# A change to a kernel

A Trainium2 kernel in raw Bass. Each change is traced through the code before it is run; then its result is given, and at the end why.

## The inputs

From the reference program:

~~~python
D_MODEL = 1024
BATCH = 1
SEQ = 256
DEPTH = 1
N_HEADS = 8
HEAD_DIM = 128
ATTN_WIDTH = N_HEADS * HEAD_DIM
ROPE_THETA = 10000.0
IDX_HEADS = 8
IDX_DIM = 64
IDX_TOPK_MAX = 256
Q_BLOCK = 32
SGU_GROUPS = 8
SGU_WIDTH = 1024
SGU_GROUP_DIM = SGU_WIDTH // SGU_GROUPS
CHUNK = 128
N_GROUPS = 4
EXPERTS_PER_GROUP = 8
N_EXPERTS = N_GROUPS * EXPERTS_PER_GROUP
TOP_K_INNER = 2
D_EXPERT = 256
NORM_EPS = 1e-6
SPLIT_SIZES = (ATTN_WIDTH, ATTN_WIDTH, ATTN_WIDTH,
               IDX_HEADS * IDX_DIM, IDX_DIM, IDX_HEADS,
               SGU_WIDTH, SGU_WIDTH,
               D_MODEL, D_MODEL)
D_IN_PROJ = sum(SPLIT_SIZES)
HEAD_DIM_2 = 64
A_HEADS = 4
B_HEADS = 4
C_HEADS = 8
C_KV_HEADS = 2
A_W = A_HEADS * HEAD_DIM_2
B_W = B_HEADS * HEAD_DIM_2
C_QW = C_HEADS * HEAD_DIM_2
C_KVW = C_KV_HEADS * HEAD_DIM_2
N_BRANCH = 3
IN_SIZES = (A_W, A_W, A_W, B_W, B_W, B_W, B_HEADS, C_QW, C_KVW, C_KVW, D_MODEL, D_MODEL, D_MODEL)
IN_COLS = sum(IN_SIZES)
MOBA_BLOCK = 256
def setup_inputs(seed=0):
    out = dict(first_inputs(seed))
    for name, value in second_inputs(seed + 1).items():
        if name != "x":
            out[name + "_2"] = value
    return out
def setup_inputs(seed=0):
    import zlib
    import numpy as np
    out = dict(_drawn_inputs(seed))
    spreads = {}
    factors = {'sgu_norm_g': 2.796,
     'b_router_group': 4.862,
     'b_router_expert': 3.831,
     'ln1_2': 2.712,
     'sinks_2': 5.041,
     'conv_b_2': 3.824,
     'ln2_2': 3.273}
    for name, (base, spread) in spreads.items():
        noise = np.random.default_rng([zlib.crc32(name.encode()), seed]).standard_normal(out[name].shape)
        drawn = base * np.exp(spread * noise) if base else spread * noise
        out[name] = __import__('jax').numpy.asarray(drawn.astype(out[name].dtype))
    for name, factor in factors.items():
        out[name] = (out[name] * factor).astype(out[name].dtype)
    return out
~~~

## The kernel

This version passes the check below. Parts that the changes do not touch are left out, as marked.

~~~python
import numpy as np
import concourse.bass as bass
from concourse import mybir
from contextlib import ExitStack
P = 128
S = 256
NT = S // P
D = 1024
KT = D // P
HEADS = 8
IDX_HEADS = 8
IDX_DIM = 64
# ... lines 13 to 15 left out
EXPERTS = 32
FE = 256
BANK = 512
UNIT = 512
STAGES = 2
QUAD = 4
TOPK_ROUNDS = SELECT // 8
POOL_SPLITS = (("pc", 0),)
CAP = P // QUAD
QUADS = EXPERTS // QUAD
# ... lines 26 to 29 left out
WIDTH = {"kiwi": P, "vvf": 388, "qbkc": 384}
# ... lines 31 to 38 left out
VA0, QB0, FB0, QC0, KC0, VC0, GATE0 = 512, 768, 1536, 1540, 2052, 2180, 2308
C_G1, C_SGU, C_LN1, C_LN2, C_CONVB, C_TAP0, C_TAP1, C_TAP2 = 0, 8, 16, 24, 32, 76, 120, 164
# ... lines 41 to 67 left out
    def unit(name, i, fills, dmas=1):
# ... lines 69 to 155 left out
    units_one = len(units)
    for half in range(2):
        steps.append({"op": "split", "unit": units_one, "half": half})
    for half in range(2):
# ... lines 160 to 239 left out
        after = next(n for n, s in enumerate(steps) if (s.get("kind"), s.get("i")) == behind)
# ... lines 241 to 251 left out
    for half in range(2):
# ... lines 253 to 256 left out
    counts, where = {"pj": 0, "at": 0}, {}
# ... lines 258 to 275 left out
def two_blocks(nc, a, out):
# ... lines 277 to 280 left out
    units, units_one, steps, counts, where = schedule()
    ctx = ExitStack()
    with ctx:
# ... lines 284 to 287 left out
        r32 = mybir.dt.float32r
# ... lines 289 to 292 left out
        def at_kib(name, kib, shape, dt=fp32):
            return nc.alloc_sbuf_tensor_at(name, shape, dt, offset=base + int(kib * KIB))
# ... lines 295 to 304 left out
        x_hi = at_kib("x_hi", 104, [P, KT, S], r32)
        x_lo = at_kib("x_lo", 112, [P, KT, S], r32)
# ... lines 307 to 331 left out
        wide_g = at_kib("wide_g", 0, [P, D])
# ... lines 333 to 362 left out
        forget = [v_tok[:, 0, 640:D], v_tok[:, 1, 640:D], qk[:, 13 * S:13 * S + 384], qk[:, 13 * S + 384:16 * S]]
# ... lines 364 to 366 left out
        vec = at_kib("vec", 204, [P, 216])
        small = at_kib("small", 204.875, [P, 288])
        r_row = at_kib("r_row", 206, [P, S])
        w_forget = at_kib("w_forget", 207.125, [P, KT, HEADS_B])
# ... lines 371 to 379 stand in the diff
            return small[:, used[0] - n:used[0]]
        iota32 = cell(CAP)
# ... lines 382 to 390 left out
        npass_i = cell(1).bitcast(i32)
# ... lines 392 to 406 left out
        spread = qk[:, 512:768]
        xg = [qk[:, c:c + D].rearrange("p (k c) -> p k c", k=KT) for c in (768, 2560)]
        silu_g, act_tok = qk[:, 1792:2048], qk[:, 2048:2304]
        act_feat = qk[:, 2304:2560].rearrange("p (f c) -> p f c", f=2)
        y_slots = [qk[:, c:c + D] for c in (768, 2560)]
# ... lines 412 to 415 left out
        ps = ctx.enter_context(nc.psum_tensor("ps", [P, 8, BANK], fp32))
# ... lines 417 to 419 left out
        first_in, first_hi = [sem("first_in0"), sem("first_in1")], sem("first_hi")
        scat0, left_scat, rstd2_ready = sem("scat0"), sem("left_scat"), sem("rstd2_ready")
# ... lines 422 to 432 left out
        bias_out, bias_in, normf_in, lnf_in, out_done = sem("bias_out"), sem("bias_in"), sem("normf_in"), sem("lnf_in"), sem("out_done")
        pj_full, at_full = sem("pj_full"), sem("at_full")
# ... lines 435 to 440 left out
        xf_act, xf_dve = sem("xf_act"), sem("xf_dve")
# ... lines 442 to 454 left out
        up_last_in, down_last_in = sem("up_last_in"), [sem("down_last_in0"), sem("down_last_in1")]
        pick_ready, gate_pick_ready = sem("pick_ready"), sem("gate_pick_ready")
        gather_a, gather_b, spread_full, spread_ready = sem("gather_a"), sem("gather_b"), sem("spread_full"), sem("spread_ready")
        xg_a, xg_b, up_a, up_full = sem("xg_a"), sem("xg_b"), sem("up_a"), sem("up_full")
        silu_ready, act_ready, act_tr, actf_ready = sem("silu_ready"), sem("act_ready"), sem("act_tr"), sem("actf_ready")
        down_a, down_b, y_a, y_b, scattered = sem("down_a"), sem("down_b"), sem("y_a"), sem("y_b"), sem("scattered")
# ... lines 461 to 478 left out
        def pj_wait_free(eng, n):
            if n >= 4:
                eng.wait_ge(pj_free[n % 4], n // 4)
# ... lines 482 to 495 left out
        def norm_bank(i, b):
            if i == 0:
                return (1, 2, 3, 5)[b]
            at = next(n for n, s in enumerate(steps) if s["op"] == "norm" and s["i"] == i)
            after = next(s for s in steps[at:] if s["op"] in ("pj", "ffn"))
            return (after.get("n", 0) + b) % 4
        def wait_split(eng, n, half=1):
            done = [s for s in steps if s["op"] == "split" and (s["unit"], s["half"]) <= (n, half)]
            pool = sum(s["pool"] for s in done)
            first = 2 if n > 0 else half + 1
            eng.wait_ge(lo_ready, first + len(done) - pool)
            if pool:
                eng.wait_ge(pool_lo_ready, pool)
# ... lines 509 to 518 left out
        def split_pair(n):
            if n < units_one:
                return w_hi[:, n % STAGES, :], w_lo[:, n % STAGES, :]
            return ff_pair(n % STAGES)
# ... lines 523 to 526 left out
        def staged3(n, cols=UNIT):
            return staged(n)[:, 0:KT * cols].rearrange("p (k c) -> p k c", c=cols)
        def parts(pair, cols=UNIT):
            return [w[:, 0:KT * UNIT // cols * cols].rearrange("p (k c) -> p k c", c=cols) for w in pair]
        def first_parts(half):
            ks, cols = slice(half * KT // 2, (half + 1) * KT // 2), WIDTH["vvf"]
            hi, lo = parts(split_pair(units_one), cols)
# ... lines 534 to 565 left out
        def expert_up(p, half, j, last=False):
# ... lines 567 to 577 left out
        def expert_down(p, j, last=False):
            if last:
                return down_last[j]
            if p == 0:
                return moe_down[:, j, :, :]
            return (down_odd_a if j < 2 else down_odd_b)[:, j % 2, :, :]
        def out2(h):
            kind, qt, _, half, _, _ = head2(h)
            return slice(half * HD2, half * HD2 + HD2), {"a": qt, "b": qt - 2, "c": qt - 4}[kind]
        @block.sync
        def _(eng):
            w_in = a["w_in"][0].rearrange("(k p) n -> p k n", p=P)
            w_in2 = a["w_in_2"][0].rearrange("(k p) n -> p k n", p=P)
            wa = a["w_branch_a"][0].rearrange("(k p) n -> p k n", p=P)
            wb = a["w_branch_b"][0].rearrange("(k p) n -> p k n", p=P)
# ... lines 593 to 598 stand in the diff
                if name == "kiwi":
                    eng.dma_start(staged3(n, P), w_in[:, :, KI0:KI0 + P]).then_inc(full, 16)
                elif name in first:
                    c = first[name] + i * UNIT
                    eng.dma_start(staged3(n), w_in[:, :, c:c + UNIT]).then_inc(full, 16)
                elif name in ("wa", "wb", "wo", "wo2"):
# ... lines 605 to 615 stand in the diff
                    eng.dma_start(dst[:, :, 256:384], w_in2[:, :, KC0:KC0 + 128]).then_inc(full, 16)
                elif name == "qka":
                    for half in range(2):
                        ks = slice(half * KT // 2, (half + 1) * KT // 2)
                        eng.dma_start(staged3(n)[:, ks, :], w_in2[:, ks, 0:UNIT]).then_inc((second_in, full)[half], 16)
                elif name == "kbvb":
                    eng.dma_start(staged3(n), w_in2[:, :, 1024:1024 + UNIT]).then_inc(full, 16)
                elif name == "qc":
                    dst = staged(n).rearrange("p (k i j c) -> p k i j c", k=KT, j=2, c=HD2)
                    src = w_in2[:, :, QC0:QC0 + UNIT].rearrange("p k (j i c) -> p k j i c", j=2, c=HD2)
                    for j in range(2):
                        for k in range(KT):
                            eng.dma_start(dst[:, k, :, j, :], src[:, k, j, :, :]).then_inc(full, 16)
                elif name == "g2":
                    c = GATE0 + i * UNIT
                    eng.dma_start(staged3(n), w_in2[:, :, c:c + UNIT]).then_inc(full, 16)
                elif name == "pab":
                    dst = staged(n).rearrange("p (k c) -> p k c", c=D)
                    eng.dma_start(dst[:, 0:2, :], a["w_pa_2"][0].rearrange("(k p) n -> p k n", p=P)).then_inc(full, 16)
                    eng.dma_start(dst[:, 2:4, :], a["w_pb_2"][0].rearrange("(k p) n -> p k n", p=P)).then_inc(full, 16)
                elif name == "pc":
                    dst = staged(n).rearrange("p (k c) -> p k c", c=D)
# ... lines 638 to 666 left out
            w_down = a["w_expert_out"][0].rearrange("e (p f) n -> p e f n", p=P)
            low, high = range(0, 2), range(2, 4)
# ... lines 669 to 686 left out
            def load_rest(it0):
                def next_quad(i, p):
                    eng.wait_ge(up_a, i * 2 + 1 + p + it0)
                    load_up(i * 2 + 2 + p, p, 0)
                    eng.wait_ge(up_full, i * 2 + 1 + p + it0)
                    load_up(i * 2 + 1 + p, 1 - p, 1, high if p == 0 else range(QUAD))
                    if p == 1:
                        load_up(i * 2 + 3, 1, 1, low)
                    eng.wait_ge(down_b, i * 2 + 1 + p + it0)
                with eng.Fori(0, QUADS // 2 - 2) as i:
# ... lines 697 to 699 left out
                next_quad(QUADS // 2 - 2, 0)
                load_down(QUADS - 2, 0)
                eng.wait_ge(up_a, QUADS - 2 + it0)
                load_up(QUADS - 2, 0, 1, last=True)
                eng.wait_ge(up_full, QUADS - 2 + it0)
                load_up(QUADS - 1, 1, 0, last=True)
# ... lines 706 to 716 stand in the diff
                if n >= STAGES:
                    wait_split(eng, n - STAGES)
# ... lines 719 to 721 left out
                if (units[n]["name"], units[n]["i"]) == ("v", 1):
                    eng.dma_start(w_forget[:, :, :], w_in2[:, :, FB0:FB0 + HEADS_B]).then_inc(forget_in, 16)
                if (units[n]["name"], units[n]["i"]) == ("ga", 0):
                    eng.wait_ge(rope_parts, 11)
                    eng.wait_ge(at_full, where["score", IDX_HEADS - 1] + 1)
                    load_down(1, 1, range(1, 2))
                if (units[n]["name"], units[n]["i"]) == ("wb", 1):
                    eng.wait_ge(at_full, where["av", HEADS - 1] + 1)
# ... lines 730 to 736 left out
            for half in range(2):
                wait_split(eng, units_one - 2, half)
# ... lines 739 to 741 left out
            for half in range(2):
                wait_split(eng, units_one - 1, half)
                load_up(0, 0, 0, range(2 + half, 3 + half))
            eng.wait_ge(pj_full, units[units_one - 2]["read"])
            load_up(0, 0, 1, low)
            load_down(0, 0, low)
            eng.wait_ge(wo_read, 1)
            load_down(0, 0, high)
            eng.wait_ge(wo_read, 2)
            load_down(1, 1, range(3, 4))
            eng.wait_ge(pj_full, units[units_one - 1]["read"])
            load_up(0, 0, 1, high)
            load_down(1, 1, range(2, 3))
            load_rest(0)
            eng.wait_ge(npass_ready, 1)
# ... lines 757 to 762 stand in the diff
                    eng.wait_ge(down_b, r * QUADS - 1)
                    load_down(0, 0)
                    eng.wait_ge(down_b, r * QUADS)
                    load_up(1, 1, 0)
# ... lines 767 to 773 stand in the diff
                    eng.wait_ge(bias_out, 16)
# ... lines 775 to 784 stand in the diff
                load(n)
            w_up2 = a["w_up_2"][0].rearrange("(k p) (b n) -> b p k n", p=P, b=2)
            w_down2 = a["w_down_2"][0].rearrange("(f p) n -> p f n", p=P)
            def load_ff_up(u, p):
# ... lines 789 to 791 left out
                cols = slice(u * 256, u * 256 + 256) if static else bass.ds(u * 256, 256)
                for b in range(2):
                    dst = ff_stage(p).rearrange("p (k b c) -> p k b c", k=KT, b=2)[:, :, b, :]
                    eng.dma_start(dst, w_up2[b][:, :, cols]).then_inc(ff_up_in[p], 16)
# ... lines 796 to 802 left out
            eng.wait_ge(at_full, where["mt", 3] + 1)
# ... lines 804 to 810 left out
            eng.dma_start(wide_g2, a["ln_f_2"].unsqueeze(0).broadcast_to([P, D])).then_inc(lnf_in, 16)
# ... lines 812 to 824 left out
        def _(eng):
            mm = eng.matmul
            eng.wait_ge(consts_ready, 3)
            def three(out, still, moving, first, last):
# ... lines 829 to 834 stand in the diff
                    coming.pop(0)[1]()
            def by_features(bank, c0, w, c, x=(x_hi, x_lo), f0=0, k0=0, kt=KT):
# ... lines 837 to 841 left out
            def by_tokens(bank, c0, n, t, w, c, x=(x_hi, x_lo), ks=range(KT)):
                for k in ks:
# ... lines 844 to 846 left out
                return last
            def by_rows(bank, w, f, ks):
# ... lines 849 to 855 stand in the diff
            def keys_by_features(bank, w):
                for half in range(2):
                    coming.pop(0)
                for k in range(KT):
                    if k % (KT // 2) == 0:
                        wait_split(eng, 0, k // (KT // 2))
                    eng.wait_ge(xf_act, k + 1)
                    mm(ps[:, bank, 0:S], w[0][:, k, 0:P], x_hi[:, k, :], start=k == 0, stop=False)
                    mm(ps[:, bank, 0:S], w[1][:, k, 0:P], x_hi[:, k, :], start=False, stop=False)
                for k in range(KT):
                    eng.wait_ge(xf_dve, k + 1)
                    last = mm(ps[:, bank, 0:S], w[0][:, k, 0:P], x_lo[:, k, :], start=False, stop=k == KT - 1)
                return last
            def high_parts_first(bank, unit, w):
                for half in range(2):
                    coming.pop(0)
                    eng.wait_ge(hi_ready, hi_count(unit, half))
                    for m in range(2):
                        for k in range(half * KT // 2, (half + 1) * KT // 2):
                            for x in (x_hi, x_lo):
                                mm(ps[:, bank, m * S:(m + 1) * S], w[0][:, k, m * P:(m + 1) * P], x[:, k, :],
                                   start=(m, k) == (0, 0) and x is x_hi, stop=False, skip_group_check=True)
                for half in range(2):
                    wait_split(eng, unit, half)
                    for m in range(2):
                        for k in range(half * KT // 2, (half + 1) * KT // 2):
# ... lines 882 to 890 stand in the diff
                    wait_split(eng, s["unit"])
                elif s["first"] and kind != "qka":
                    for half in range(2):
                        coming.append((half * KT // 2, (lambda half=half: eng.wait_ge(first_hi, half + 1)) if kind == "vvf"
# ... lines 895 to 939 left out
                elif kind in ("wo", "wo2") and i == 0:
                    ahead = 4 if kind == "wo" else 6
                    by_tokens(bank, 0, BANK, 0, w, 0, ks=range(0, ahead))
                    for inner in steps:
                        if inner.get("inside") == (kind, 0):
                            fill_at(inner)
                    last = by_tokens(bank, 0, BANK, 0, w, 0, ks=range(ahead, KT))
# ... lines 947 to 970 stand in the diff
                elif kind == "kbvb":
                    if i == 1:
# ... lines 973 to 986 left out
                last.then_inc(pj_full, 1)
# ... lines 988 to 1133 left out
            def open_banks(t):
                for b in (2 * t, 2 * t + 1):
                    eng.wait_ge(at_free[b], (where["lg", 0] - b) // 4 + 1)
                    mm(ps[:, 4 + b, :], ident[:, :].bitcast(bf16)[:, 0:P], tri[:, :].bitcast(bf16), start=True, stop=True,
                       skip_group_check=True).then_inc(bank_open, 1)
            def route():
                def gather_of(half, t):
                    for kk in range(4):
                        k = 4 * half + kk
                        last = mm(ps[:, half, kk * P:(kk + 1) * P], xs_tok[:, t, k * P:(k + 1) * P],
                                  pick[:, t, :, :].rearrange("p e c -> p (e c)"), start=(t == 0 and kk == 0), stop=(t == 1),
                                  skip_group_check=True)
# ... lines 1146 to 1167 left out
                mm(ps[:, 2, 0:32], tri[:, 0:P], chosen[:, 1, :], start=False, stop=True).then_inc(rank_full, 1)
                for t in range(NT):
                    last = mm(ps[:, 3, 0:32], tri[:, P:S], chosen[:, t, :], start=(t == 0), stop=(t == 1))
                last.then_inc(rank_full, 1)
                eng.wait_ge(pick_ready, 1)
# ... lines 1173 to 1181 stand in the diff
                        eng.wait_ge(xs_ready, t + 1)
                    src = h_tok if i == 2 else xs_tok
                    for k in ks:
                        bank, c = norm_bank(i, k // 2), (k % 2) * S + t * P
                        fills = sum(1 for s in steps[:steps.index(cur)] if s["op"] == "pj" and s["n"] % 4 == bank)
                        if t == 0 and k % 2 == 0 and fills:
                            eng.wait_ge(pj_free[bank], fills)
# ... lines 1189 to 1195 stand in the diff
                eng.wait_ge(y_a, freed)
                eng.wait_ge(y_b, freed)
                for half in range(2):
                    for kk in range(4):
                        k = 4 * half + kk
                        for t in range(NT):
# ... lines 1202 to 1207 stand in the diff
                eng.wait_ge(act_ready, it + 1)
                for half in range(2):
                    if half == 1:
                        if not final:
                            gather(it + 1, it + 1)
                        eng.wait_ge(gate_pick_ready, it + 1)
                        eng.wait_ge(actf_ready, it + 1)
# ... lines 1215 to 1217 left out
                        last.then_inc(spread_full, 1)
                    eng.wait_ge((xg_a, xg_b)[half], it + 1)
                    if half == 0 and not final:
                        eng.wait_ge(moe_in[(0, 4)[p]], it * 32 + (64, 32)[p])
                    elif half == 0:
                        eng.wait_ge(moe_in[1], (r + 1) * (48 * (QUADS - 2) + 64))
# ... lines 1224 to 1227 left out
                    else:
                        eng.wait_ge(moe_in[1], r * (48 * (QUADS - 2) + 64) + (q - p) * 48 + (64, 96)[p])
                        if p == 1:
                            eng.wait_ge(more_in, r * (16 * (QUADS - 2)) + (q - p) * 16 + 32)
                    for kk in range(4):
                        k = 4 * half + kk
                        for j in range(QUAD):
                            last = mm(ps[CAP * j:CAP * (j + 1), 2, :], xg[p][:, k, CAP * j:CAP * (j + 1)],
                                      expert_up(p, half, j, tail)[:, kk, :], start=(k == 0), stop=(k == KT - 1),
                                      skip_group_check=True)
                    last.then_inc((up_a, up_full)[half], 1)
                eng.wait_ge(act_ready, it + 2)
# ... lines 1240 to 1242 left out
                eng.wait_ge(actf_ready, it + 2)
                if not final:
                    eng.wait_ge(xg_b, it + 2)
                if p == 0:
                    eng.wait_ge(moe_in[2], it * 32 + 64)
# ... lines 1248 to 1271 stand in the diff
                eng.wait_ge(spread_ready, it + 1)
                for t in range(NT):
                    for half in range(2):
                        if t == 0:
                            eng.wait_ge((y_a, y_b)[half], it + 2)
# ... lines 1277 to 1283 stand in the diff
                        for p in range(2):
                            quad(r, i * 2 + p, p)
                    eng.wait_ge(npass_ready, 1)
                    eng.reg_load(count, npass_i[0:1, 0:1])
                    quad(r, QUADS - 2, 0, True)
                    quad(r, QUADS - 1, 1, True)
                eng.wait_ge(residual_in, 4)
                count = eng.alloc_register("passes")
# ... lines 1292 to 1297 stand in the diff
                for primed in (ff_conv, ff_down):
                    eng.sem_inc(primed, 1)
# ... lines 1300 to 1303 left out
                def first_up():
                    w = parts(ff_pair(1))
                    eng.wait_ge(ff_lo, 1)
                    wait_read(eng, "at", "ft", 1)
                    for half in range(2):
# ... lines 1309 to 1312 left out
                        for n, m in enumerate((2, 3, 0, 1)):
# ... lines 1314 to 1316 left out
                            for k in range(half * KT // 2, (half + 1) * KT // 2):
                                for b, f in ((0, 0), (0, 1), (1, 0)):
                                    last = mm(ps[:, bank, c0:c0 + S], w[b][:, k, m * P:(m + 1) * P], (f_hi, f_lo)[f][:, k, :],
                                              start=(m % 2, k, b, f) == (0, 0, 0, 0), stop=(k, b) == (KT - 1, 1),
                                              skip_group_check=True)
# ... lines 1322 to 1332 left out
                def down(u, p):
                    eng.wait_ge(ffd_lo, u + 1)
                    eng.wait_ge(ff_act_lo, u + 1)
                    pair = ff_down_pair(u)
                    order = [(m, t, hf) for m in range(2) for t in range(NT) for hf in range(2)]
                    if isinstance(u, int) and u == FFN_UNITS - 1:
                        order = [(m, t, hf) for t in range(NT) for hf in range(2) for m in range(2)]
                    for m, t, hf in order:
                        still = [x[:, p, m, t * P:(t + 1) * P] for x in (act_hi, act_lo)]
                        c = m * D + hf * BANK
                        moving = [x[:, c:c + BANK] for x in pair]
                        for b, f in ((0, 0), (0, 1), (1, 0)):
                            last = mm(ps[:, last_sum(t, hf), :], still[b], moving[f], start=False, stop=False,
                                      skip_group_check=True)
                        if isinstance(u, int) and u == FFN_UNITS - 1 and m == 1:
                            last.then_inc(last_bank, 1)
                    if not isinstance(u, int) or u < FFN_UNITS - 1:
                        last.then_inc(ff_down, 1)
# ... lines 1351 to 1379 left out
        def _(eng):
# ... lines 1381 to 1396 left out
            def norm(i):
                if i == 0:
                    for t in range(NT):
                        squares_of(i, t)
                g0 = (C_G1, None, C_LN1, C_LN2)[i]
                if i == 0:
                    split(0, 0)
# ... lines 1404 to 1413 stand in the diff
                if n == units_one + 1:
                    eng.wait_ge(*((second_in, 16), (loaded[u["stage"]], u["loaded"]))[half])
                if half == 0:
                    if n != units_one + 1:
                        eng.wait_ge(loaded[u["stage"]], u["loaded"])
                    if n >= STAGES:
                        eng.wait_ge(pj_full, units[n - STAGES]["read"])
                cols = slice(half * u["size"] // 2, (half + 1) * u["size"] // 2)
                act(split_pair(n)[0][:, cols], staged(n)[:, cols], ACT.Copy).then_inc(hi_ready, 1)
            def split_first(half):
                eng.wait_ge(first_in[half], 16 * 2)
                if half == 0:
                    eng.wait_ge(forget_in, 16)
                for hi, _, src in first_parts(half):
                    last = act(hi, src, ACT.Copy)
                last.then_inc(first_hi, 1)
            def split_tiles(hi, src, f):
                act(hi[:, f:f + 2, :], src[:, f:f + 2, :], ACT.Copy).then_inc(act_split, 1)
            def evac_pj(s):
# ... lines 1433 to 1452 left out
                elif kind == "g2":
                    dst = (su_tok, sv_tok, ga_tok)[i // 4]
# ... lines 1455 to 1570 left out
            def moe():
# ... lines 1572 to 1586 left out
                passes = eng.value_load(npass_i[0:1, 0:1], min_val=1, max_val=S // CAP)
# ... lines 1588 to 1595 left out
            def ff_split_up(u, p, halves=range(2)):
# ... lines 1597 to 1601 left out
                for half in halves:
                    cols = slice(half * KT * UNIT // 2, (half + 1) * KT * UNIT // 2)
# ... lines 1604 to 1651 left out
            for s in steps:
                if s["op"] == "split":
                    if s["unit"] not in (units_one, units_one + 1):
                        split(s["unit"], s["half"])
                    elif s["unit"] == units_one and s["half"] == 0:
                        split_first(0)
# ... lines 1658 to 1661 left out
                        squares_of(3, 1)
                    else:
                        ff_split_up(1, 1)
# ... lines 1665 to 1671 stand in the diff
                elif s["op"] == "trig":
                    trig()
# ... lines 1674 to 1693 left out
        def _(eng):
            tt, ts, stt = eng.tensor_tensor, eng.tensor_scalar, eng.scalar_tensor_tensor
# ... lines 1696 to 1716 left out
            def norm(i):
                if i != 2:
                    for t in range(0 if i == 0 else 1, NT):
                        norm_tile(i, t)
                if i == 3:
                    return
                g0 = (C_G1, None, C_LN1, C_LN2)[i]
                if i == 0:
# ... lines 1725 to 1738 stand in the diff
                if n == units_one:
                    eng.wait_ge(first_hi, half + 1)
                else:
                    eng.wait_ge(hi_ready, hi_count(n, half))
                if n == units_one:
                    for hi, lo, src in first_parts(half):
                        last = tt(lo, src, hi.bitcast(fp32), ALU.subtract)
                    last.then_inc(lo_ready, 1)
                    return
                hi, lo = split_pair(n)
                tt(lo[:, cols], staged(n)[:, cols], hi[:, cols].bitcast(fp32), ALU.subtract).then_inc(lo_ready, 1)
            splits = [0]
            def split_tiles(lo, src, hi, f):
                splits[0] += 1
                eng.wait_ge(act_split, splits[0])
                tt(lo[:, f:f + 2, :], src[:, f:f + 2, :], hi[:, f:f + 2, :].bitcast(fp32), ALU.subtract).then_inc(dve_split, 1)
            def ff_split_up(u, p, halves=range(2)):
                for half in halves:
                    eng.wait_ge(ff_hi, u * 2 + half + 1)
                    cols = slice(half * KT * UNIT // 2, (half + 1) * KT * UNIT // 2)
                    hi, lo = ff_pair(1 - p)
# ... lines 1760 to 2083 left out
            def sgunorm():
# ... lines 2085 to 2100 left out
                for t in range(NT):
                    ts(sv_tok[:, t, :], sv_tok[:, t, :], mv[:, t, 0:1], rstd[:, t:t + 1], ALU.subtract, ALU.mult).then_inc(sgu_normed, 1)
            def moe():
                def gathered(it, q, p):
                    eng.wait_ge(gate_pick_ready, it)
                    for t in range(NT):
                        last = pick_slots(t, q)
# ... lines 2108 to 2118 stand in the diff
                            gathered(it0 + i * 2 + p + 1, i * 2 + p + 1, 1 - p)
# ... lines 2120 to 2144 stand in the diff
                    hi, lo = ff_down_pair(u)
                    tt(lo, ff_down_stage(p), hi.bitcast(fp32), ALU.subtract).then_inc(ffd_lo, 1)
                def unit(u, p):
                    eng.wait_ge(ff_up, u + 1)
                    for b in range(2):
                        wide = ps[:, 2 * p + b, :].rearrange("p (m t) -> p m t", m=2)
                        tt(wide, wide, r_row[:, :].unsqueeze(1).broadcast_to([P, 2, S]), ALU.mult).then_inc(ff_scaled, 1)
# ... lines 2152 to 2172 left out
                    tt(flat(act_lo), silu_ff[:, p, :], flat(act_hi).bitcast(fp32), ALU.subtract).then_inc(ff_act_lo, 1)
# ... lines 2174 to 2179 left out
                    unit(i * 2, 0)
                    unit(i * 2 + 1, 1)
                unit(FFN_UNITS - 3, 0)
                unit(FFN_UNITS - 2, 1)
                unit(FFN_UNITS - 1, 0)
                eng.wait_ge(lnf_in, 16)
                for b in range(4):
                    eng.wait_ge(last_squares, b + 1)
                    cols = slice(b % 2 * BANK, (b % 2 + 1) * BANK)
                    tt(h_tok[:, b // 2, cols], ps[:, last_sum(b // 2, b % 2), :], wide_g2[:, cols], ALU.mult).then_inc(scaled, 1)
                    if b % 2 == 1:
                        last_norm(b // 2)
            def between_norm():
# ... lines 2193 to 2197 left out
                step(ts(ms, ms, 1.0 / D, EPS, ALU.mult, ALU.add))
# ... lines 2199 to 2395 left out
~~~

## The check

Each version is built for the chip and then run in the instruction-level simulator with its race detector on. The run must end, and the outputs must be finite and agree with the reference within bounds. A version can fail by a data race, a semaphore race, a deadlock, NaN or inf, wrong values, a read of memory that it has not written, or a refusal by the build. The simulator fills memory that was never written with NaN and refuses most reads of bytes that still belong to an earlier tile. The race detector takes semaphore waits and drains, with what follows from them, as order. Queue order serves between TensorE's matmuls and transposes, except in the row-tile case below; on another engine it does not order a compute instruction's write after an earlier compute instruction's read, whatever the distance. It also counts as data races, when nothing orders them, two engines on one PSUM bank and 32-partition quadrant, reads included; two matmuls from different row tiles of one tiling mode into one bank and quadrant; and two Pool instructions in which different Q7 cores both read or both write the same 16 partitions, the cores being counted from each operand's start partition. A wait on an engine's compute instruction covers its earlier compute instructions. Most reads of SBUF or PSUM bytes last written under another tensor's name are refused, padding included.

## Change 1, to the kernel above

~~~diff
--- before.py
+++ after.py
@@ -371,9 +371,11 @@
         first_stage = at_kib("first_stage", 80, [P, KT * UNIT])
         stage2 = at_kib("stage2", 32, [P, STAGES, KT * UNIT])
         w_odd = at_kib("w_odd", 0, [P, STAGES, KT * UNIT], r32)
-        raw_hi = at_kib("raw_hi", 144, [P, KT, S], r32)
-        raw_lo = at_kib("raw_lo", 152, [P, KT, S], r32)
+        raw_hi = [at_kib(f"raw_hi{n}", kib, [P, KT // 2, S], r32) for n, kib in enumerate((176, 144))]
+        raw_lo = [at_kib(f"raw_lo{n}", kib, [P, KT // 2, S], r32) for n, kib in enumerate((180, 148))]
         used = [0]
+        def raw(x, k):
+            return x[k // (KT // 2)][:, k % (KT // 2), :]
         def cell(n):
             used[0] += n
             assert used[0] <= 288
@@ -593,6 +595,11 @@
             wo = a["w_out"][0].rearrange("(k p) n -> p k n", p=P)
             wo2 = a["w_o_2"][0].rearrange("(k p) n -> p k n", p=P)
             first = {"qi": QI0, "q": Q0, "k": K0, "v": V0, "su": SU0, "sv": SV0, "ga": GA0, "gb": GB0}
+            def load_first(half):
+                dst = staged3(units_one, WIDTH["vvf"])
+                ks = slice(half * KT // 2, (half + 1) * KT // 2)
+                eng.dma_start(dst[:, ks, 0:256], w_in2[:, ks, VA0:VA0 + 256]).then_inc(first_in[half], 16)
+                eng.dma_start(dst[:, ks, 256:384], w_in2[:, ks, VC0:VC0 + 128]).then_inc(first_in[half], 16)
             def load(n):
                 u = units[n]
                 name, i, full = u["name"], u["i"], loaded[u["stage"]]
@@ -605,11 +612,7 @@
                     w = {"wa": wa, "wb": wb, "wo": wo, "wo2": wo2}[name]
                     eng.dma_start(staged3(n), w[:, :, i * UNIT:(i + 1) * UNIT]).then_inc(full, 16)
                 elif name == "vvf":
-                    dst = staged3(n, WIDTH[name])
-                    for half in range(2):
-                        ks = slice(half * KT // 2, (half + 1) * KT // 2)
-                        eng.dma_start(dst[:, ks, 0:256], w_in2[:, ks, VA0:VA0 + 256]).then_inc(first_in[half], 16)
-                        eng.dma_start(dst[:, ks, 256:384], w_in2[:, ks, VC0:VC0 + 128]).then_inc(first_in[half], 16)
+                    load_first(1)
                 elif name == "qbkc":
                     dst = staged3(n, WIDTH[name])
                     eng.dma_start(dst[:, :, 0:256], w_in2[:, :, QB0:QB0 + 256]).then_inc(full, 16)
@@ -706,11 +709,15 @@
                 eng.wait_ge(down_b, QUADS - 2 + it0)
                 load_up(QUADS - 1, 1, 1, last=True)
                 eng.wait_ge(up_full, QUADS - 1 + it0)
-                for half in range(2):
-                    for j in range(QUAD):
-                        cols = slice(half * BANK, (half + 1) * BANK)
-                        e = QUADS * QUAD - QUAD + j
-                        eng.dma_start(expert_down(1, j, True)[:, :, cols], w_down[:, e, :, cols]).then_inc(down_last_in[half], 16)
+                load_last(0)
+            def load_last(half):
+                for j in range(QUAD):
+                    cols = slice(half * BANK, (half + 1) * BANK)
+                    e = QUADS * QUAD - QUAD + j
+                    eng.dma_start(expert_down(1, j, True)[:, :, cols], w_down[:, e, :, cols]).then_inc(down_last_in[half], 16)
+            def load_gain(half):
+                cols = slice(half * BANK, (half + 1) * BANK)
+                eng.dma_start(wide_g[:, cols], a["norm_f_g"][cols].unsqueeze(0).broadcast_to([P, BANK])).then_inc(normf_in, 16)
             for n in range(units_one):
                 if n == STAGES:
                     row_loads()
@@ -757,6 +764,7 @@
             passes = eng.value_load(npass_i[0:1, 0:1], min_val=1, max_val=S // CAP)
             with eng.If(passes > 1):
                 with eng.Fori(1, passes) as r:
+                    load_last(1)
                     eng.wait_ge(up_a, r * QUADS)
                     load_up(0, 0, 0)
                     load_up(0, 0, 1)
@@ -767,7 +775,11 @@
                     load_down(1, 1)
                     load_up(1, 1, 1, low)
                     load_rest(r * QUADS)
-            eng.dma_start(wide_g[:, :], a["norm_f_g"].unsqueeze(0).broadcast_to([P, D])).then_inc(normf_in, 16)
+            load_gain(0)
+            eng.wait_ge(y_b, passes * QUADS)
+            load_first(0)
+            load_last(1)
+            load_gain(1)
             for n in range(units_one, len(units)):
                 if n == units_one + STAGES + 1:
                     eng.wait_ge(down_b, passes * QUADS)
@@ -775,10 +787,7 @@
                     for p in range(0, P, COPIES):
                         skewed = bass.AP(bias_rows.tensor, P - 1 - p, [[SKEW - 1, COPIES], [COPIES * SKEW, 12], [1, S]])
                         eng.dma_start(bias2[p:p + COPIES], skewed).then_inc(bias_in, 16)
-                if n == units_one:
-                    eng.wait_ge(y_b, passes * QUADS)
-                    eng.wait_ge(up_full, passes * QUADS)
-                elif n == units_one + 1:
+                if n == units_one + 1:
                     eng.wait_ge(up_a, passes * QUADS)
                 elif n > units_one + STAGES:
                     wait_split(eng, n - STAGES)
@@ -829,6 +838,8 @@
                 mm(out, still[0], moving[0], start=first, stop=False)
                 mm(out, still[0], moving[1], start=False, stop=False)
                 return mm(out, still[1], moving[0], start=False, stop=last)
+            raw_bank = [(where["vvf", t]) % 4 for t in range(NT)]
+            raw_pair = parts(split_pair(units_one), WIDTH["vvf"])
             coming = []
             def wait_coming(k):
                 while coming and coming[0][0] <= k:
@@ -849,7 +860,7 @@
                 for m in range(2):
                     for k in ks:
                         for b, x in ((0, raw_hi), (0, raw_lo), (1, raw_hi)):
-                            last = mm(ps[:, bank, m * S:(m + 1) * S], w[b][:, k, (2 * f + m) * P:(2 * f + m + 1) * P], x[:, k, :],
+                            last = mm(ps[:, bank, m * S:(m + 1) * S], w[b][:, k, (2 * f + m) * P:(2 * f + m + 1) * P], raw(x, k),
                                       start=(m, k, b) == (0, 0, 0) and x is raw_hi, stop=(k, b) == (KT - 1, 1),
                                       skip_group_check=True)
                 return last
@@ -882,9 +893,7 @@
                             last = mm(ps[:, bank, m * S:(m + 1) * S], w[1][:, k, m * P:(m + 1) * P], x_hi[:, k, :],
                                       start=False, stop=k == KT - 1, skip_group_check=True)
                 return last
-            first_tile = 0
             def fill_pj(s):
-                nonlocal first_tile
                 n, kind, i = s["n"], s["kind"], s["i"]
                 bank = n % 4
                 if s["first"] and kind in ("pab", "pc"):
@@ -947,24 +956,22 @@
                 elif kind in ("wo", "wo2"):
                     last = by_tokens(bank, 0, BANK, i % 2, w, 0)
                 elif kind == "vvf":
+                    low, high = range(KT // 2), range(KT // 2, KT)
                     if i == 0:
-                        first_tile = bank
+                        pj_wait_free(eng, n + 1)
+                        passes = eng.value_load(npass_i[0:1, 0:1], min_val=1, max_val=S // CAP)
+                        raw_by_high(0, 0, low)
+                        last_down(passes)
+                        raw_by_high(0, 1, low[0:2])
+                        last_scatter(passes)
+                        raw_by_high(0, 1, low[2:4])
+                        raw_by_low(0, 0)
+                        norm(2, 1)
                         return
-                    for half in range(2):
-                        ks = range(half * KT // 2, (half + 1) * KT // 2)
-                        for t, b in enumerate((first_tile, bank)):
-                            for k in ks:
-                                wait_coming(k)
-                                for x in (raw_hi, raw_lo):
-                                    mm(ps[:, b, 0:388], x[:, k, t * P:(t + 1) * P], w[0][:, k, 0:388],
-                                       start=k == 0 and x is raw_hi, stop=False)
-                        wait_split(eng, s["unit"], half)
-                        for t, b in enumerate((first_tile, bank)):
-                            for k in ks:
-                                last = mm(ps[:, b, 0:388], raw_hi[:, k, t * P:(t + 1) * P], w[1][:, k, 0:388],
-                                          start=False, stop=k == KT - 1)
-                            if (t, half) == (0, 1):
-                                last.then_inc(pj_full, 1)
+                    for t in range(NT):
+                        raw_by_high(1, t, high)
+                    raw_by_low(1, 0).then_inc(pj_full, 1)
+                    last = raw_by_low(1, 1)
                 elif kind == "qbkc":
                     for m in range(2 if i == 0 else 1):
                         last = by_features(bank, m * S, w, (2 * i + m) * P)
@@ -1173,9 +1180,9 @@
                 eng.wait_ge(routed_xs, 2)
                 for half in range(2):
                     gather_of(half, 1).then_inc((gather_a, gather_b)[half], 1)
-            def norm(i):
-                halves = [range(0, KT // 2), range(KT // 2, KT)] if i == 2 else [range(KT)]
-                for t, ks in [(t, ks) for ks in halves for t in range(NT)]:
+            def norm(i, half=0):
+                ks = range(half * KT // 2, (half + 1) * KT // 2) if i == 2 else range(KT)
+                for t in range(NT):
                     if i == 2:
                         eng.wait_ge(scaled, 2 * (ks.start // (KT // 2)) + t + 1)
                     else:
@@ -1189,7 +1196,9 @@
                         last = eng.transpose(ps[:, bank, c:c + P], src[:, t, k * P:(k + 1) * P], ident[:, :])
                         if t == NT - 1 and k % 2 == 1:
                             last.then_inc(norm_tr, 1)
-                for k in range(KT if i != 0 else 0):
+                    if (i, half, t) == (2, 1, 1):
+                        raw_by_low(0, 1)
+                for k in ks if i != 0 else ():
                     coming.append((k, lambda k=k: eng.wait_ge(xf_dve, KT * (0, None, 1, 2)[i] + max(k, 1) + 1)))
             def gather(it, freed):
                 eng.wait_ge(pick_ready, it + 1)
@@ -1202,6 +1211,36 @@
                             last = mm(ps[:, half, kk * P:(kk + 1) * P], xs_tok[:, t, k * P:(k + 1) * P],
                                       pick[:, t, :, :].rearrange("p e c -> p (e c)"), start=(t == 0), stop=(t == 1))
                     last.then_inc((gather_a, gather_b)[half], 1)
+            def down_half(p, half, final):
+                for f in range(2):
+                    for j in range(QUAD):
+                        last = mm(ps[CAP * j:CAP * (j + 1), half, :], act_feat[:, f, CAP * j:CAP * (j + 1)],
+                                  expert_down(p, j, final)[:, f, half * BANK:(half + 1) * BANK], start=(f == 0), stop=(f == 1),
+                                  skip_group_check=True)
+                last.then_inc((down_a, down_b)[half], 1)
+            def scatter_half(p, t, half):
+                return mm(ps[:, 4 + 2 * t + half, :], spread[:, t * P:(t + 1) * P],
+                          y_slots[p][:, half * BANK:(half + 1) * BANK], start=False, stop=False,
+                          skip_group_check=True)
+            def last_down(passes):
+                eng.wait_ge(down_last_in[1], passes * 64)
+                down_half(1, 1, True)
+            def last_scatter(passes):
+                eng.wait_ge(y_b, passes * QUADS + 1)
+                for t in range(NT):
+                    scatter_half(1, t, 1).then_inc((scat0, scattered)[t], 1)
+            def raw_by_high(half, t, ks):
+                for k in ks:
+                    wait_coming(k)
+                    for x in (raw_hi, raw_lo):
+                        mm(ps[:, raw_bank[t], 0:388], raw(x, k)[:, t * P:(t + 1) * P], raw_pair[0][:, k, 0:388],
+                           start=k == 0 and x is raw_hi, stop=False)
+            def raw_by_low(half, t):
+                wait_split(eng, units_one, half)
+                for k in range(half * KT // 2, (half + 1) * KT // 2):
+                    last = mm(ps[:, raw_bank[t], 0:388], raw(raw_hi, k)[:, t * P:(t + 1) * P], raw_pair[1][:, k, 0:388],
+                              start=False, stop=k == KT - 1)
+                return last
             def quad(r, q, p, tail=False):
                 it = r * QUADS + q
                 final = tail and p == 1
@@ -1248,24 +1287,16 @@
                 elif not final:
                     eng.wait_ge(moe_in[3], r * (32 * (QUADS - 2)) + q * 32 + 32)
                 def down(half):
-                    for f in range(2):
-                        for j in range(QUAD):
-                            last = mm(ps[CAP * j:CAP * (j + 1), half, :], act_feat[:, f, CAP * j:CAP * (j + 1)],
-                                      expert_down(p, j, final)[:, f, half * BANK:(half + 1) * BANK], start=(f == 0), stop=(f == 1),
-                                      skip_group_check=True)
-                    last.then_inc((down_a, down_b)[half], 1)
+                    down_half(p, half, final)
                 def scatter(t, half):
-                    return mm(ps[:, 4 + 2 * t + half, :], spread[:, t * P:(t + 1) * P],
-                              y_slots[p][:, half * BANK:(half + 1) * BANK], start=False, stop=False,
-                              skip_group_check=True)
+                    return scatter_half(p, t, half)
                 if final:
                     eng.wait_ge(spread_ready, it + 1)
-                    for half in range(2):
-                        eng.wait_ge(down_last_in[half], r * 64 + 64)
-                        down(half)
-                        eng.wait_ge((y_a, y_b)[half], it + 2)
-                        for t in range(NT):
-                            scatter(t, half).then_inc((scat0, scattered)[t] if half == 1 else left_scat, 1)
+                    eng.wait_ge(down_last_in[0], r * 64 + 64)
+                    down(0)
+                    eng.wait_ge(y_a, it + 2)
+                    for t in range(NT):
+                        scatter(t, 0).then_inc(left_scat, 1)
                     return
                 for half in range(2):
                     down(half)
@@ -1277,7 +1308,7 @@
                         last = scatter(t, half)
                     last.then_inc((scat0, scattered)[t], 1)
             def moe():
-                for primed in (y_a, y_b, act_ready, actf_ready, spread_full, scattered):
+                for primed in (y_a, y_b, act_ready, actf_ready, spread_full, scattered, left_scat):
                     eng.sem_inc(primed, 1)
                 def quads(r, count):
                     with eng.Fori(0, QUADS // 2 - 1) as i:
@@ -1292,6 +1323,8 @@
                 eng.reg_mov(count, 1)
                 with eng.Fori(0, count) as r:
                     with eng.If(r > 0):
+                        last_down(r)
+                        last_scatter(r)
                         gather(r * QUADS, r * QUADS + 1)
                     quads(r, count)
             def ffn():
@@ -1404,10 +1437,12 @@
                     split(0, 1)
                     eng.wait_ge(vec_ready, 1)
                 for b in range(4):
+                    if (i, b) == (2, 2):
+                        split_first(1)
                     eng.wait_ge(norm_tr, 4 * (0, None, 1, 2)[i] + b + 1)
                     for m in range(2):
                         k = 2 * b + m
-                        act((raw_hi if i == 2 else x_hi)[:, k, :], ps[:, norm_bank(i, b), m * S:(m + 1) * S], ACT.Copy,
+                        act(raw(raw_hi, k) if i == 2 else x_hi[:, k, :], ps[:, norm_bank(i, b), m * S:(m + 1) * S], ACT.Copy,
                             scale=vec[:, g0 + k:g0 + k + 1]).then_inc(xf_act, 1)
             def split(n, half):
                 u = units[n]
@@ -1665,7 +1700,6 @@
                 elif s["op"] == "norm" and s["i"] != 3:
                     norm(s["i"])
                     if s["i"] == 2:
-                        split_first(1)
                         split(units_one + 1, 0)
                         split(units_one + 1, 1)
                         between(0)
@@ -1725,14 +1759,21 @@
                     first_vector()
                     split(0, 0)
                     split(0, 1)
+                if i == 2:
+                    raw_low_parts(1)
+                    split(units_one, 1)
+                    return
                 for k in range(KT):
                     if k % 2 == 0:
                         eng.wait_ge(xf_act, KT * (0, None, 1, 2)[i] + k + 2)
-                    hi, lo = (raw_hi, raw_lo) if i == 2 else (x_hi, x_lo)
-                    stt(lo[:, k, :], ps[:, norm_bank(i, k // 2), (k % 2) * S:(k % 2 + 1) * S], vec[:, g0 + k:g0 + k + 1],
-                        hi[:, k, :].bitcast(fp32), ALU.mult, ALU.subtract).then_inc(xf_dve, 1)
-                if i == 2:
-                    split(units_one, 1)
+                    stt(x_lo[:, k, :], ps[:, norm_bank(i, k // 2), (k % 2) * S:(k % 2 + 1) * S], vec[:, g0 + k:g0 + k + 1],
+                        x_hi[:, k, :].bitcast(fp32), ALU.mult, ALU.subtract).then_inc(xf_dve, 1)
+            def raw_low_parts(half):
+                for k in range(half * KT // 2, (half + 1) * KT // 2):
+                    if k % 2 == 0:
+                        eng.wait_ge(xf_act, KT + k + 2)
+                    stt(raw(raw_lo, k), ps[:, norm_bank(2, k // 2), (k % 2) * S:(k % 2 + 1) * S], vec[:, C_LN1 + k:C_LN1 + k + 1],
+                        raw(raw_hi, k).bitcast(fp32), ALU.mult, ALU.subtract).then_inc(xf_dve, 1)
             def split(n, half):
                 u = units[n]
                 cols = slice(half * u["size"] // 2, (half + 1) * u["size"] // 2)
@@ -2108,11 +2149,14 @@
                     last.then_inc(pick_ready, 1)
                     copy_gathered(it, p)
                     pick_gates(it, q)
-                def products(it, p):
+                def second_half(done, p):
+                    eng.wait_ge(down_b, done)
+                    eng.tensor_copy(y_slots[p][:, BANK:2 * BANK], ps[:, 1, :]).then_inc(y_b, 1)
+                def products(it, p, last=False):
                     eng.wait_ge(silu_ready, it + 1)
                     tt(act_tok, silu_g, ps[:, 2, S:2 * S], ALU.mult).then_inc(act_ready, 1)
-                    eng.wait_ge(down_b, it + 1)
-                    eng.tensor_copy(y_slots[p][:, BANK:2 * BANK], ps[:, 1, :]).then_inc(y_b, 1)
+                    if not last:
+                        second_half(it + 1, p)
                 def quads(it0):
                     with eng.Fori(0, QUADS // 2 - 1) as i:
                         for p in range(2):
@@ -2120,25 +2164,29 @@
                             products(it0 + i * 2 + p, p)
                     gathered(it0 + QUADS - 1, QUADS - 1, 1)
                     products(it0 + QUADS - 2, 0)
-                    products(it0 + QUADS - 1, 1)
+                    products(it0 + QUADS - 1, 1, True)
                 quads(0)
                 passes = eng.value_load(npass_i[0:1, 0:1], min_val=1, max_val=S // CAP)
                 with eng.If(passes > 1):
                     with eng.Fori(1, passes) as r:
+                        second_half(r * QUADS, 1)
                         flat = rank.rearrange("p t e -> p (t e)")
                         ts(flat, flat, float(CAP), None, ALU.subtract).then_inc(pos_updated, 1)
                         eng.wait_ge(pos_updated, r)
                         gathered(r * QUADS, 0, 0)
                         quads(r * QUADS)
-                eng.wait_ge(normf_in, 16)
                 for hf in range(2):
                     half = slice(hf * BANK, (hf + 1) * BANK)
+                    if hf == 1:
+                        second_half(passes * QUADS, 1)
+                    eng.wait_ge(normf_in, 16 * (hf + 1))
                     eng.wait_ge(*((left_scat, passes * NT), (scat0, passes * QUADS))[hf])
                     tt(h_tok[:, 0, half], ps[:, 4 + hf, :], wide_g[:, half], ALU.mult).then_inc(scaled, 1)
-                    if hf == 1:
-                        eng.wait_ge(scattered, passes * QUADS + 1)
+                    eng.wait_ge(*((left_scat, passes * NT + 1), (scattered, passes * QUADS + 1))[hf])
                     eng.wait_ge(scaled, 2 * hf + 1)
                     tt(h_tok[:, 1, half], ps[:, 6 + hf, :], wide_g[:, half], ALU.mult).then_inc(scaled, 1)
+                    if hf == 0:
+                        raw_low_parts(0)
             def ffn():
                 def split_down(u, p):
                     eng.wait_ge(ffd_hi, u + 1)
~~~

### Trace

1. Hunks in order.
- `raw_hi`/`raw_lo` become two pairs of 4 KiB tensors at 176/180 (k 0-3) and 144/148 (k 4-7); `raw(x, k)` is added.
- Sync: `load_first(half)` is split out, and "vvf" now loads only half 1.
- `load_last(half)` is split. `load_gain(half)` loads half of `wide_g`, with 16 on `normf_in` each.
- Pass loop: `load_last(1)` is put in front. After the loop come `load_gain(0)`, the `y_b` wait, `load_first(0)`, `load_last(1)` and `load_gain(1)`. The `up_full` wait is dropped.
- PE: `raw_bank` and `raw_pair` are added, `by_rows` reads through `raw`, and the vvf fill is interleaved with `last_down`, `last_scatter` and `norm(2, 1)`.
- PE: the final quad does only half 0, and `left_scat` is primed.
- ACT: `split_first(1)` moves into `norm(2)` before b = 2.
- DVE: `raw_low_parts`, `second_half`, and a new tail with waits on `normf_in`, `left_scat`, `scat0` and `scattered`.

2. Shapes. [128, 4, 256] at 4 bytes is 4096 bytes per partition, so 176+4 = 180 and 144+4 = 148 abut exactly. `x[k // 4][:, k % 4, :]` stays in range for k 0..7. What else lies at 176..184 KiB is in left-out lines and cannot be decided.

3. Does the deferred down half meet its counts? With passes = 1, `load_last(0)` adds 64 to `down_last_in[0]`, and `load_last(1)` adds 64 to `down_last_in[1]` once. `last_down(passes)` waits 1*64. With passes = 2, the loop trip r = 1 issues the first `load_last(1)`, PE at r = 1 waits 64, and the tail issues the second, waited at 128. The counts agree.

4. Is there a wait cycle? Primed `y_b` is 1, and quad 6's copy makes it 8. Sync waits `passes * QUADS` = 8, so it needs only quad 6, whose copy `products(it0 + QUADS - 2, 0)` still performs. Next comes `last_down`, giving `down_b` 8, then `second_half(8, 1)` giving `y_b` 9, then `last_scatter` waiting 9. For r = 1 in the loop, DVE's `second_half(r * QUADS, 1)` precedes `gathered`, matching PE's order of `last_down`, `last_scatter`, `gather`. No cycle appears.

5. DVE tail counts. `left_scat` is primed at 1, and the last pass raises it to 2 for t = 0 and 3 for t = 1 when passes is 1. The waits are `passes * NT` = 2 and then 3. `scat0` reaches 8 and `scattered` 9 in the right order. All increments come from PE in program order.

6. DVE between the halves. `raw_low_parts(0)` waits `xf_act` 10 and 12, which ACT gives for b = 0 and 1 after PE's `norm(2, 0)`, which needs `scaled` 1 and 2. Those are incremented before `raw_low_parts(0)`, so this is not circular. ACT's move of `split_first(1)` before b = 2 needs `first_in[1]` at 32, and sync issues that without waiting on ACT or the norm.

7. PSUM. The raw banks coincide with `norm_bank(2, 0)` and `norm_bank(2, 1)`. The first matmul at k = 0 waits for `xf_dve` through `max(k, 1) + 1`, so both chunks of that bank have been read. Tile 1 comes after tile 0 has waited to k = 3. Bank 1 of `last_down` must differ from both raw banks, because `raw_by_high(0, 1, low[0:2])` follows before any `y_b` wait. The value of n % 4 depends on left-out schedule lines. `norm(2, 1)` comes after the `y_b` wait in `last_scatter`, so bank 1 is then read out.

8. `coming`. Norm entries for k 0..3 precede the `first_hi` entries in append order; the lines after the append, where any ordering would be done, are left out. The earlier version had the same mixture with k 0..7, so the new list places no new demand. Entries 4..7 are appended by `norm(2, 1)` before `raw_by_high(1, t, high)` reads them.

9. The dropped wait. The dropped `eng.wait_ge(up_full, passes * QUADS)` held the load into `staged(units_one)` until quad 7's up matmuls were done. `y_b` 8 proves only quad 6. Whether the `last=True` buffers share those bytes is left out, so this remains an unproven possibility.

10. `normf_in`. Before, one DMA raised it by 16 and one wait asked for 16. Now `load_gain(0)` and `load_gain(1)` both do `.then_inc(normf_in, 16)`, and DVE does `eng.wait_ge(normf_in, 16 * (hf + 1))`. Can the wait for 16 be met by the wrong DMA? Sync between the two does `eng.wait_ge(y_b, passes * QUADS)`, `load_first(0)` and `load_last(1)`. None of these waits on `normf_in`, and neither of the two loads waits for a DMA to complete.

11. Does the `y_b` wait order it indirectly? That value comes from DVE's copy of quad 6, which precedes DVE's first `normf_in` wait in its own program. So DVE's passing 16 cannot be what releases `load_gain(1)`, and no printed wait elsewhere reads `normf_in`. Both DMAs may be in flight while DVE waits for 16.

12. Does the shared queue close it? The Trainium skill's "DMA: Bandwidth & Descriptors" says that a DMA's increments come from up to 16 engines finishing independently, that completion is not FIFO per issuing engine, and that two DMAs in flight on one semaphore can meet a wait before the earlier one has landed. So 10 increments of the first gain load plus 6 of the second can make 16. Then `tt(h_tok[:, 0, half], ps[:, 4 + hf, :], wide_g[:, half], ...)` may read gain columns 0..511 before they land.

13. A contrast inside the kernel: these halves, each waited for on its own, get separate semaphores (`first_in[half]`, `(second_in, full)[half]`, `down_last_in[half]`). The gain halves do not. The wait for 32 at hf = 1 is sound, being the total; the wait for 16 is the unsound one.

14. Weighing. The counts, PSUM reuse and wait graph hold as far as printed, and the `up_full` removal and the new addresses stay open on unseen layout. The one fault supported by printed lines is the wait for `normf_in` 16, which increments of two unordered DMAs can meet, on every pass count. A semaphore race is expected to be reported first, ahead of a possible data race on staging bytes.

Verdict before the run: it fails with a semaphore race (chance of passing: 24 in 100).

### Result

The version failed with a semaphore race.

~~~text
SemaphoreRace: DVE (I-7137) waits for semaphore $144 normf_in >= 16, which can be met by SP (I-676) (incremented it to 16) and also by SP (I-687) (incremented it to 32): on hardware the wait may pass after either.
~~~

## Trying a fix

Steps 10 to 12 found it: DVE I-7137 is the wait for `normf_in` 16; SP I-676, to 16, is `load_gain(0)`, and I-687, to 32, is `load_gain(1)`. The repair must order the second gain's increments after the first's; a wait on sync does so without another semaphore.

~~~diff
--- before.py
+++ after.py
@@ -780,4 +780,5 @@
             load_first(0)
             load_last(1)
+            eng.wait_ge(normf_in, 16)
             load_gain(1)
             for n in range(units_one, len(units)):
~~~

Only `load_gain(0)` can now raise `normf_in` to 16, since sync passes that count before issuing `load_gain(1)`; 32 still means both. Sync waits only for its own DMA, so no cycle arises, and no count or space changes. The main risk is a hidden data race: the dropped `up_full` wait and the tensors at 176 to 184 KiB rest on left-out lines, so passing is only moderately likely. Chance of passing: 66 in 100.

The patched version passed the check.

The pass confirms that the added wait makes the count of 16 belong to `load_gain(0)` alone; the patched version was not run on a chip. It cures the fault and gives up an overlap: sync now holds `load_gain(1)` and the later unit loads until the first gain half has landed. Ordering the increments was not the only repair, as the try puts it: another of the semaphores that the kernel already has, raised for the second half in `load_gain` and named in the DVE wait, with any other wait on it recounted, could mend it without that hold.

## Why change 1 failed

The Trainium skill's "DMA: Bandwidth & Descriptors" decides it: a DMA's increments come from engines that finish independently, so two DMAs in flight can fill one count. Between two DMAs on one semaphore, an increment that a wait did not count is safe only when ordered after that wait or after the increments it counted. Before the change, one DMA raised `normf_in` and 16 was the total. On a chip the result could be wrong: the multiply may read `wide_g` columns 0 to 511 before they land.

The trace in hindsight. Steps 10, 11 and 12 decided it, and they hold. Also recounted and right: `y_b` 8 then 9, `down_last_in[1]` 64 and 128, `left_scat` 2 and 3, `xf_act` 10 and 12. Steps 2, 7, 8 and 9 left points to unprinted lines. The patched version keeps the dropped `up_full` wait of step 9, the new addresses and the bank choice, and it passes, so in the simulator none of them is a fault.

To carry over. When one DMA is split into two on the same semaphore, check that the second cannot be issued until the first has landed or the consumer has passed its wait for the first 16; otherwise only a wait for the total is sound.
